# A change to a kernel

A Trainium2 kernel in Tile for eight cores. Each change is traced through the code before it is run; then its result is given, and at the end why.

## The inputs

From the reference program:

~~~python
D_MODEL = 2048
BATCH = 1
SEQ = 512
DEPTH = 1
DEC_BATCH = 1
DEC_SEQ = 1024
PAST_LEN = 128
HEAD_DIM = 64
N_HEADS_A = 16
N_KV_HEADS_A = 4
GROUP_A = N_HEADS_A // N_KV_HEADS_A
WINDOW = 128
BLOCK = 128
N_HEADS_B = 8
D_A = N_HEADS_A * HEAD_DIM
D_KV_A = N_KV_HEADS_A * HEAD_DIM
D_B = N_HEADS_B * 2 * HEAD_DIM
D_MIX = D_A + D_B
SPLIT_WIDTHS = [D_A, D_KV_A, D_KV_A, D_A, D_B, D_B, D_B, D_B]
D_IN_PROJ = sum(SPLIT_WIDTHS)
SPLIT_POINTS = [int(c) for c in np.cumsum(SPLIT_WIDTHS)[:-1]]
NUM_BUCKETS = 32
MAX_DISTANCE = 128
EPS = 1e-6
kernel_name = "hymba_swa_sink_diffattn_t5bias_encoder"
_drawn_inputs = setup_float32
def setup_float32(seed: int = 0) -> dict:
    key = jax.random.key(0)
    ks = jax.random.split(key, 13)
    f32 = jnp.float32
    return {
        "x_prompt": jax.random.normal(ks[0], (BATCH, SEQ, D_MODEL), f32),
        "x_sample": jax.random.normal(ks[1], (DEC_BATCH, DEC_SEQ, D_MODEL), f32),
        "norm_g": 1.0 + 0.05 * jax.random.normal(ks[2], (DEPTH, D_MODEL), f32),
        "w_in": jax.random.normal(ks[3], (DEPTH, D_MODEL, D_IN_PROJ), f32) * D_MODEL ** -0.5,
        "w_out": jax.random.normal(ks[4], (DEPTH, D_MIX, D_MODEL), f32) * D_MIX ** -0.5,
        "sink": 0.5 * jax.random.normal(ks[5], (DEPTH, N_HEADS_A), f32),
        "lambda_q1": 0.1 * jax.random.normal(ks[6], (DEPTH, HEAD_DIM), f32),
        "lambda_k1": 0.1 * jax.random.normal(ks[7], (DEPTH, HEAD_DIM), f32),
        "lambda_q2": 0.1 * jax.random.normal(ks[8], (DEPTH, HEAD_DIM), f32),
        "lambda_k2": 0.1 * jax.random.normal(ks[9], (DEPTH, HEAD_DIM), f32),
        "subln_g": 1.0 + 0.05 * jax.random.normal(ks[10], (DEPTH, 2 * HEAD_DIM), f32),
        "rel_bias": 0.1 * jax.random.normal(ks[11], (NUM_BUCKETS, N_HEADS_A + N_HEADS_B), f32),
        "final_g": 1.0 + 0.05 * jax.random.normal(ks[12], (D_MODEL,), f32),
    }
def setup_float32(seed=0):
    import zlib
    import numpy as np
    out = dict(_drawn_inputs(seed))
    spreads = {}
    factors = {'sink': 8.0, 'lambda_q1': 6.483, 'lambda_k2': 8.0, 'subln_g': 3.083}
    for name, (base, spread) in spreads.items():
        noise = np.random.default_rng([zlib.crc32(name.encode()), seed]).standard_normal(out[name].shape)
        drawn = base * np.exp(spread * noise) if base else spread * noise
        out[name] = __import__('jax').numpy.asarray(drawn.astype(out[name].dtype))
    for name, factor in factors.items():
        out[name] = (out[name] * factor).astype(out[name].dtype)
    return out
def setup_inputs():
    return {k: jnp.asarray(v).astype(jnp.bfloat16) for k, v in setup_float32(0).items()}
~~~

## The kernel

This version passes the check below.

~~~python
import numpy as np
import ml_dtypes
from concourse import bass, mybir
from concourse.libnrt import PhysicalAddress, get_dma_mask_from_physical, logical_to_physical_core_id
BF = mybir.dt.bfloat16
F32 = mybir.dt.float32
ACTF = mybir.ActivationFunctionType
OP = mybir.AluOpType
AX = mybir.AxisListType
GROUPS = [list(range(8))]
D = 2048
EPS = 1e-6
KB_ = 1024
def input_shard_spec():
    return {}
def _bucket(rel):
    n = abs(rel)
    if n < 8:
        b = n
    else:
        b = 15
        for lo, hi, v in ((8, 12, 8), (12, 16, 9), (16, 23, 10), (23, 32, 11), (32, 46, 12), (46, 64, 13), (64, 91, 14)):
            if lo <= n < hi:
                b = v
    return b + (16 if rel > 0 else 0)
def _consts():
    oh = np.zeros((32, 512), np.float32)
    mask = np.ones((3, 512), np.float32)
    for i in range(511):
        rel = 255 - i
        oh[_bucket(rel), i] = 1.0
        if abs(rel) > 128:
            mask[0:2, i] = 0.0
    ident = np.eye(128, dtype=np.float32)
    anti = ident[::-1].copy()
    pair = (np.arange(128)[:, None] % 32 == np.arange(128)[None, :] % 32).astype(np.float32) / D
    bf = ml_dtypes.bfloat16
    return oh.astype(bf), mask, ident.astype(bf), anti.astype(bf), pair
def kernel(tc, ins, outs):
    nc = tc.nc
    oh_np, mask_np, ident_np, anti_np, pair_np = _consts()
    c_oh = nc.inline_tensor(oh_np, name="c_oh")
    c_mask = nc.inline_tensor(mask_np, name="c_mask")
    c_id = nc.inline_tensor(ident_np, name="c_id")
    c_anti = nc.inline_tensor(anti_np, name="c_anti")
    c_pair = nc.inline_tensor(pair_np, name="c_pair")
    w_in = ins["w_in"][0]
    w_out = ins["w_out"][0]
    xs = ins["x_sample"][0]
    xp = ins["x_prompt"][0]
    u_dram = nc.dram_tensor("u_scratch", [3, 512], BF)
    pidS = nc.sync.partition_id()
    pidP = nc.gpsimd.partition_id()
    with (
        tc.sbuf_pool(name="map", bufs=1) as mp,
        tc.sbuf_pool(name="keep", bufs=1) as kp,
        tc.sbuf_pool(name="work", bufs=2) as wk,
        tc.psum_pool(name="psum", bufs=1) as ps,
    ):
        def mtile(shape, dt, name, off):
            return mp.tile(shape, dt, name=name, offset=off)
        xT = [mtile([128, 8, 8, 128], BF, f"xT{b}", b * 16 * KB_) for b in range(3)]
        Wt = mtile([128, 16, 384], BF, "Wt", 48 * KB_)
        Wg = mtile([128, 16, 512], BF, "Wg", 60 * KB_)
        xown = [mtile([128, 2, 1024], BF, f"xown{b}", (112 + 4 * b) * KB_) for b in range(3)]
        mine = [mtile([128, 8, 128], BF, f"mine{b}", (106 + 2 * b) * KB_) for b in range(3)]
        WO_OFF = [0, 4, 8, 12, 116, 120, 124, 16, 20, 24, 28, 48, 52, 56, 32, 36]
        man = tc.manual_schedule(engines={mybir.EngineType.PE, mybir.EngineType.Pool, mybir.EngineType.DVE, mybir.EngineType.Activation, mybir.EngineType.SP})
        man.__enter__()
        xsrc = [xs[0:512], xs[512:1024], xp]
        par = pidS % 2
        def load_x(b):
            rows = bass.ds((pidS // 2) * 128, 128)
            nc.sync.dma_start(out=xown[b][:, 0, :], in_=xsrc[b][rows, bass.ds(par * 1024, 1024)])
            nc.sync.dma_start(out=xown[b][:, 1, :], in_=xsrc[b][rows, bass.ds((1 - par) * 1024, 1024)])
        load_x(0)
        ident = kp.tile([128, 128], BF, name="ident")
        nc.scalar.dma_start(out=ident[:], in_=c_id[:, :])
        grow = kp.tile([8, 128], BF, name="grow")
        nc.sync.dma_start(out=grow[:], in_=ins["norm_g"][0].rearrange("(k p) -> k p", p=128)[bass.ds(par * 8, 8), :])
        w_k = w_in.rearrange("(k p) c -> p k c", p=128)
        def load_w(kg):
            sl = slice(kg * 4, kg * 4 + 4)
            o = []
            own = lambda c0: bass.ds(pidS * 128 + c0, 128)
            prs = lambda c0: bass.ds((pidS // 2) * 64 + c0, 64)
            for dst, src in ((Wt[:, sl, 0:128], own(2560)), (Wt[:, sl, 128:256], own(3584)), (Wt[:, sl, 256:384], own(0)),
                             (Wg[:, sl, 0:64], prs(1024)), (Wg[:, sl, 64:128], prs(1280)), (Wg[:, sl, 128:256], own(1536)),
                             (Wg[:, sl, 256:384], own(4608)), (Wg[:, sl, 384:512], own(5632))):
                o.append(nc.sync.dma_start(out=dst, in_=w_k[:, sl, src]))
            return o
        load_w(0)
        oh = kp.tile([32, 512], BF, name="oh")
        nc.sync.dma_start(out=oh[:], in_=c_oh[:, :])
        mask = kp.tile([3, 512], F32, name="mask")
        nc.sync.dma_start(out=mask[:], in_=c_mask[:, :])
        anti = kp.tile([128, 128], BF, name="anti")
        nc.sync.dma_start(out=anti[:], in_=c_anti[:, :])
        rb = kp.tile([32, 3], BF, name="rb")
        nc.sync.dma_start(out=rb[:, 0:2], in_=ins["rel_bias"][:, bass.ds(pidS * 2, 2)])
        nc.sync.dma_start(out=rb[:, 2:3], in_=ins["rel_bias"][:, bass.ds(pidS + 16, 1)])
        w_after = load_w(2)
        load_w(1)
        load_x(1)
        load_w(3)
        load_x(2)
        bcon = kp.tile([128, 4], BF, name="bcon")
        nc.sync.dma_start(out=bcon[:, 0:1], in_=ins["rel_bias"][15:16, bass.ds(pidS + 16, 1)].partition_broadcast(128))
        nc.sync.dma_start(out=bcon[:, 1:2], in_=ins["rel_bias"][31:32, bass.ds(pidS + 16, 1)].partition_broadcast(128))
        nc.sync.dma_start(out=bcon[:, 2:4], in_=ins["sink"][0:1, bass.ds(pidS * 2, 2)].partition_broadcast(128))
        lam4 = kp.tile([128, 4, 64], BF, name="lam4")
        for i, n in enumerate(("lambda_q1", "lambda_k1", "lambda_q2", "lambda_k2")):
            nc.sync.dma_start(out=lam4[:, i, :], in_=ins[n][0:1, :].partition_broadcast(128))
        subr = kp.tile([128, 128], BF, name="subr")
        nc.sync.dma_start(out=subr[:], in_=ins["subln_g"][0:1, :].partition_broadcast(128))
        pair = kp.tile([128, 128], F32, name="pair")
        nc.sync.dma_start(out=pair[:], in_=c_pair[:, :])
        neghalf = kp.tile([128, 1], F32, name="neghalf")
        nc.vector.memset(neghalf[:], -0.5)
        obs = [kp.tile([128, 129], F32, name=f"ob{i}") for i in range(3)]
        for i in range(3):
            nc.vector.memset(obs[i][:, 128:129], (128 * EPS) ** 0.5)
        gT = kp.tile([128, 8], F32, name="gT")
        pg = ps.tile([128, 8], BF, name="pg", tag="tp")
        nc.tensor.transpose(pg[:], grow[:], ident[0:8, 0:8])
        nc.vector.tensor_copy(gT[:], pg[:])
        mas = [kp.tile([128, 8, 2, 32], BF, name=f"ma{u}") for u in range(6)]
        cm1 = tc.collective(replica_groups=GROUPS, shared_outs=[t[:] for t in xT] + [t[:] for t in mas[:3]], sems=10)
        cc1 = cm1.__enter__()
        def hold(inst, until, why):
            tc.add_manual_dep(inst, until.name, mybir.DependencyInfo(mybir.DependencyClass.Sync, mybir.DependencyReason.DATA), reason=why)
        def prep(b):
            x2 = xown[b]
            junk = mtile([128, 1024], BF, f"junkA{b}", 124 * KB_)
            junk2 = mtile([128, 1024], BF, f"junkB{b}", 126 * KB_)
            ss = wk.tile([128, 2], F32, name=f"ss{b}", tag="ssx")
            nc.scalar.activation(junk[:], x2[:, 1, :], ACTF.Square, scale=D ** -0.5, accum_out=ss[:, 0:1])
            nc.vector.tensor_tensor_reduce(out=junk2[:], in0=x2[:, 0, :], in1=x2[:, 0, :], scale=1.0 / D, scalar=0.0,
                                           op0=OP.mult, op1=OP.add, accum_out=ss[:, 1:2])
            ms = wk.tile([128, 1], F32, name=f"ms{b}", tag="msx")
            nc.vector.tensor_scalar(ms[:], ss[:, 0:1], ss[:, 1:2], EPS, OP.add, OP.add)
            rr = wk.tile([128, 1], F32, name=f"rr{b}", tag="rrx")
            nc.gpsimd.tensor_tensor(rr[:], ms[:], neghalf[:], OP.pow)
            nc.vector.tensor_scalar(x2[:, 0, :], x2[:, 0, :], rr[:], None, OP.mult)
            for q in range(2):
                pt = ps.tile([128, 4, 128], BF, name=f"pt{b}{q}", tag="st" if b == 0 else "tp", bufs=2 if b == 0 else 1)
                for k in range(4):
                    kk = 4 * q + k
                    nc.tensor.transpose(pt[:, k, :], x2[:, 0, kk * 128:kk * 128 + 128], ident[:])
                st_ = 2 if b == 0 and q == 0 else 4
                for k0 in range(0, 4, st_):
                    kk = 4 * q + k0
                    ev = nc.vector.tensor_tensor(mine[b][:, kk:kk + st_, :], pt[:, k0:k0 + st_, :],
                                                 gT[:, kk:kk + st_].unsqueeze(2).broadcast_to([128, st_, 128]), OP.mult)
                if b == 0 and q == 1:
                    hold(w_after[0].ins, ev.ins, "weights behind the first gather")
            if b > 0:
                gather(b, ((0, 4, 2 * b + 1), (4, 8, 2 * b + 2)))
        def gather(b, pieces, after=None):
            incs = []
            for lo, hi, q in pieces:
                incs.append(cc1.remote_dma_broadcast_einops(xT[b][:, :, lo:hi, :], mine[b][:, lo:hi, :], remote_sem=cc1.sems[q],
                                                            repeat="R p k f -> S p R k f"))
                if after is not None:
                    hold(cc1.triggers[-1].ins, after.ins, "second half behind the weights")
            for (lo, hi, q), inc in zip(pieces, incs):
                cc1.wait_inc(cc1.sems[q], inc, acquire=[xT[b][:, :, lo:hi, :]])
        prep(0)
        gather(0, ((0, 2, 0), (2, 4, 1)))
        E = kp.tile([128, 3, 384], BF, name="E")
        Hk = kp.tile([128, 3, 384], BF, name="Hk")
        def u_table():
            pu = ps.tile([3, 512], F32, name="pu", tag="tp")
            nc.tensor.matmul(pu[:], lhsT=rb[:], rhs=oh[:], start=True, stop=True)
            uf = kp.tile([3, 512], F32, name="uf")
            nc.scalar.activation(uf[:], pu[:], ACTF.Exp)
            ub = kp.tile([3, 512], BF, name="ub")
            nc.vector.tensor_tensor(ub[:], uf[:], mask[:], OP.mult)
            nc.gpsimd.dma_start(out=u_dram[:, :], in_=ub[:])
        def hk_load():
            for h in range(3):
                base = u_dram[h:h + 1, 0:384]
                src = bass.AP(tensor=base.tensor, offset=base.offset, ap=[[1, 128], [1, 384]])
                nc.gpsimd.dma_start(out=Hk[:, h, :], in_=src)
        def e_tables():
            for h in range(3):
                pe = ps.tile([128, 384], F32, name=f"pe{h}", tag="tp")
                nc.tensor.matmul(pe[:], lhsT=anti[:], rhs=Hk[:, h, :], start=True, stop=True)
                nc.vector.tensor_copy(E[:, h, :], pe[:])
        SEQ = [(0, 1024), (1024, 512)]
        qA = kp.tile([128, 1536], BF, name="qA")
        qB = kp.tile([128, 1536], BF, name="qB")
        kB = kp.tile([128, 1536], BF, name="kB")
        kA = kp.tile([128, 1536], BF, name="kA")
        vv = kp.tile([128, 12, 194], BF, name="vv")
        g2 = kp.tile([128, 12, 256], BF, name="g2")
        nc.gpsimd.memset(vv[:, :, 64:65], 1.0)
        nc.gpsimd.memset(vv[:, :, 193:194], 1.0)
        SLOT = {"qB": 0, "kB": 128, "qA": 256}
        QK = {"qA": qA, "qB": qB, "kB": kB}
        KORD = [0, 1, 2, 3, 8, 9, 10, 11, 4, 5, 6, 7, 12, 13, 14, 15]
        def mm_T(acc, b, nm, k):
            nc.tensor.matmul(acc, lhsT=Wt[:, k, SLOT[nm]:SLOT[nm] + 128], rhs=xT[b][:, k // 8:8:2, k % 8, :], start=(k == KORD[0]), stop=(k == KORD[-1]))
        def mm_tok(acc, b, i, k):
            nc.tensor.matmul(acc, lhsT=xT[b][:, 2 * i + k // 8, k % 8, :], rhs=Wg[:, k, :], start=(k == KORD[0]), stop=(k == KORD[-1]))
        def ev_T(acc, b, nm):
            nc.scalar.copy(QK[nm][:, b * 512:b * 512 + 512], acc)
        def ev_tok(acc, b, i):
            t = b * 4 + i
            th = wk.tile([128, 2, 128], F32, name=f"th{t}", tag="th")
            gsrc = acc[:, 0:512].rearrange("p (s c) -> p s c", s=2)[:, :, 128:256]
            nc.scalar.activation(th[:], gsrc, ACTF.Tanh, scale=0.5)
            nc.vector.scalar_tensor_tensor(g2[:, t, :].rearrange("p (s c) -> p s c", s=2), th[:], 1.0, gsrc, OP.add, OP.mult)
            nc.gpsimd.tensor_tensor(g2[:, t, 128:256], g2[:, t, 128:256], sub4[:], OP.mult)
            kd = wk.tile([128, 2, 64], BF, name=f"kd{t}", tag="kd", bufs=4)
            nc.vector.tensor_copy(kd[:], acc[:, 0:64].unsqueeze(1).broadcast_to([128, 2, 64]))
            nc.vector.tensor_copy(vv[:, t, 0:64], acc[:, 64:128])
            nc.vector.tensor_copy(vv[:, t, 65:193], acc[:, 256:384])
            KD[t] = kd
        KD = {}
        def tr_k(t):
            kd = KD[t]
            pk = ps.tile([128, 128], BF, name=f"pk{t}", tag="tp")
            nc.tensor.transpose(pk[:], kd[:].rearrange("p a d -> p (a d)"), ident[:])
            nc.vector.tensor_copy(kA[:, t * 128:t * 128 + 128], pk[:])
        PB = {}
        PBOFF = [76, 80, 84, 88, 92, 96, 100, 112]
        def b_scores(s, kb, q0):
            t0, n = SEQ[s]
            nb = n // 128
            if q0 == 0:
                if s == 1:
                    PB[s, kb] = mtile([128, 2, 512], BF, f"PBp{kb}", (104 + 2 * kb) * KB_)
                else:
                    PB[s, kb] = mtile([128, 2, 1024], BF, f"PBs{kb}", PBOFF[kb] * KB_)
            pb = PB[s, kb]
            if True:
                st = ps.tile([128, 2, 512], F32, name=f"stB{s}{kb}{q0}", tag="st", bufs=2)
                for c in range(2):
                    nc.tensor.matmul(st[:, c, :], lhsT=kB[64 * c:64 * c + 64, t0 + kb * 128:t0 + kb * 128 + 128],
                                     rhs=qB[64 * c:64 * c + 64, t0 + q0:t0 + q0 + 512], start=True, stop=True)
                a, z = q0 // 128, q0 // 128 + 4
                segs = [(a, min(z, kb - 1), bconf[:, 1:2]), (max(a, kb - 1), min(z, kb + 2), None), (max(a, kb + 2), z, bconf[:, 0:1])]
                for lo, hi, bias in segs:
                    if lo >= hi:
                        continue
                    o = pb[:, :, lo * 128:hi * 128]
                    i_ = st[:, :, lo * 128 - q0:hi * 128 - q0]
                    if bias is None:
                        nc.scalar.activation(o, i_, ACTF.Exp, scale=0.125)
                        j0 = (lo - kb + 1) * 128
                        w = (hi - lo) * 128
                        nc.vector.tensor_tensor(o, o, E[:, 2:3, j0:j0 + w].broadcast_to([128, 2, w]), OP.mult)
                    else:
                        nc.scalar.activation(o, i_, ACTF.Exp, scale=0.125, bias=bias)
        PA = {}
        def a_scores(s, kb):
            t0, n = SEQ[s]
            nb = n // 128
            lo, hi = max(0, kb - 1), min(nb, kb + 2)
            w = (hi - lo) * 128
            j0 = (lo - kb + 1) * 128
            st = ps.tile([128, 2, 512], F32, name=f"stA{s}{kb}", tag="st", bufs=2)
            for h in range(2):
                nc.tensor.matmul(st[:, h, 0:w], lhsT=kA[64 * h:64 * h + 64, t0 + kb * 128:t0 + kb * 128 + 128],
                                 rhs=qA[64 * h:64 * h + 64, t0 + lo * 128:t0 + hi * 128], start=True, stop=True)
            pa = wk.tile([128, 2, 384], BF, name=f"PA{s}{kb}", tag="PA", bufs=8)
            PA[s, kb] = (pa, lo)
            nc.scalar.activation(pa[:, :, 0:w], st[:, :, 0:w], ACTF.Exp, scale=0.125)
            nc.vector.tensor_tensor(pa[:, :, 0:w], pa[:, :, 0:w], E[:, 0:2, j0:j0 + w], OP.mult)
        def new_mT(u):
            return wk.tile([128, 8, 2, 32], BF, name=f"mT{u}", tag="mT", bufs=3)
        MX = {}
        def pv_block(s, qb, tag="pv"):
            t0, n = SEQ[s]
            nb = n // 128
            t = t0 // 128 + qb
            nbuf = 1 if tag == "pv" else 2
            if tag == "st":
                pv = ps.tile([128, 2, 512], F32, name=f"pv{t}", tag=tag, bufs=2)[:, 0, :]
            else:
                pv = ps.tile([128, 512], F32, name=f"pv{t}", tag=tag, bufs=nbuf)
            kbs = list(range(max(0, qb - 1), min(nb, qb + 2)))
            for h in range(2):
                for kb in kbs:
                    pa, lo = PA[s, kb]
                    j = (qb - lo) * 128
                    nc.tensor.matmul(pv[:, 129 * h:129 * h + 65], lhsT=pa[:, h, j:j + 128], rhs=vv[:, t0 // 128 + kb, 0:65],
                                     start=(kb == kbs[0]), stop=(kb == kbs[-1]))
            for c in range(2):
                for kb in range(nb):
                    nc.tensor.matmul(pv[:, 194 + 129 * c:323 + 129 * c], lhsT=PB[s, kb][:, c, qb * 128:qb * 128 + 128],
                                     rhs=vv[:, t0 // 128 + kb, 65:194], start=(kb == 0), stop=(kb == nb - 1))
            rc = wk.tile([128, 4], F32, name=f"rc{t}", tag="rc", bufs=4)
            nc.vector.tensor_tensor(rc[:], pv[:, 64:452:129], es4[:], OP.add)
            nc.vector.reciprocal(rc[:], rc[:])
            nc.vector.tensor_tensor(rc[:], rc[:], mul4[:], OP.mult)
            t1 = wk.tile([128, 128], F32, name=f"t1{t}", tag="t1")
            nc.scalar.activation(t1[:], pv[:, 194:322], ACTF.Copy, scale=rc[:, 2:3])
            ob = obs[t % 3]
            nc.vector.scalar_tensor_tensor(ob[:, 0:128], pv[:, 323:451], rc[:, 3:4], t1[:], OP.mult, OP.add)
            mx = wk.tile([128, 256], BF, name=f"mx{t}", tag="mx")
            for h in range(2):
                nc.vector.scalar_tensor_tensor(mx[:, 64 * h:64 * h + 64], pv[:, 129 * h:129 * h + 64], rc[:, h:h + 1],
                                               g2[:, t, 64 * h:64 * h + 64], OP.mult, OP.mult)
            oj = wk.tile([128, 129], BF, name=f"oj{t}", tag="oj")
            sB = wk.tile([128, 1], F32, name=f"sB{t}", tag="sB", bufs=4)
            nc.scalar.activation(oj[:], ob[:], ACTF.Square, scale=128 ** -0.5, accum_out=sB[:])
            rB = wk.tile([128, 1], F32, name=f"rB{t}", tag="rB", bufs=4)
            nc.gpsimd.tensor_tensor(rB[:], sB[:], neghalf[:], OP.pow)
            MX[t] = (mx, ob, rB)
        def tr_m(t, mT):
            mx, ob, rB = MX[t]
            nc.vector.scalar_tensor_tensor(mx[:, 128:256], ob[:, 0:128], rB[:], g2[:, t, 128:256], OP.mult, OP.mult)
            pm = ps.tile([128, 2, 128], BF, name=f"pm{t}", tag="tp")
            for a in range(2):
                nc.tensor.transpose(pm[:, a, :], mx[:, 128 * a:128 * a + 128], ident[:])
            qi = t % 2
            nc.vector.tensor_copy(mT[:, 4 * qi:4 * qi + 4, :, :].rearrange("p s a t -> p a s t"),
                                  pm[:].rearrange("p a (s t) -> p a s t", s=4))
        def a2a(u, mT):
            cc, sem = (cc1, 7 + u) if u < 3 else (CC2[0], 3 + u)
            inc = cc.remote_dma_broadcast_einops(mas[u][:], mT[:], remote_sem=cc.sems[sem], rearrange="R p S a t -> S p R a t")
            cc.wait_inc(cc.sems[sem], inc, acquire=[mas[u][:]])
        CC2 = []
        accs = []
        accs.append(ps.tile([128, 512], F32, name="ip0", tag="mm", bufs=2))
        accs.append(ps.tile([128, 512], F32, name="ip1", tag="mm", bufs=2))
        s0 = ps.tile([128, 2, 512], F32, name="ip2", tag="st", bufs=2)
        s1 = ps.tile([128, 2, 512], F32, name="ip3", tag="st", bufs=2)
        a6 = ps.tile([128, 512], F32, name="ip6", tag="pv")
        views = [accs[0][:], accs[1][:], s0[:, 0, :], s0[:, 1, :], s1[:, 0, :], s1[:, 1, :], a6[:]]
        for j, k in enumerate(KORD):
            for i, nm in enumerate(("qB", "kB", "qA")):
                mm_T(views[i], 0, nm, k)
            for i in range(4):
                mm_tok(views[3 + i], 0, i, k)
            if j == 0:
                u_table()
                gather(0, ((4, 8, 2),), w_after[4])
                hk_load()
            if j == 10:
                prep(1)
        prep(2)
        fgb = kp.tile([128, 512], BF, name="fgb")
        xres = kp.tile([128, 6, 512], BF, name="xres")
        def out_consts():
            for j in range(4):
                hs = slice(32 * j, 32 * j + 32)
                cs = slice(512 * j, 512 * j + 512)
                nc.sync.dma_start(out=fgb[hs, :], in_=ins["final_g"][cs].unsqueeze(0).partition_broadcast(32))
                nc.sync.dma_start(out=xres[hs, 0:4, :], in_=xs.rearrange("(u t) c -> t u c", u=4)[bass.ds(pidS * 32, 32), :, cs])
                nc.sync.dma_start(out=xres[hs, 4:6, :], in_=xp.rearrange("(u t) c -> t u c", u=2)[bass.ds(pidS * 32, 32), :, cs])
        out_consts()
        bconf = kp.tile([128, 2], F32, name="bconf")
        nc.vector.tensor_copy(bconf[:], bcon[:, 0:2])
        es4 = kp.tile([128, 4], F32, name="es4")
        nc.vector.memset(es4[:], 0.0)
        nc.scalar.activation(es4[:, 0:2], bcon[:, 2:4], ACTF.Exp)
        lj = kp.tile([128, 64], F32, name="lj")
        ls = kp.tile([128, 2], F32, name="ls")
        for i in range(2):
            nc.vector.tensor_tensor_reduce(out=lj[:], in0=lam4[:, 2 * i, :], in1=lam4[:, 2 * i + 1, :], scale=1.0, scalar=0.0,
                                           op0=OP.mult, op1=OP.add, accum_out=ls[:, i:i + 1])
        nc.scalar.activation(ls[:], ls[:], ACTF.Exp)
        mul4 = kp.tile([128, 4], F32, name="mul4")
        nc.vector.memset(mul4[:, 0:2], 0.5)
        nc.vector.memset(mul4[:, 2:3], 1.0)
        nc.vector.tensor_tensor(mul4[:, 3:4], ls[:, 1:2], ls[:, 0:1], OP.subtract)
        nc.vector.tensor_scalar(mul4[:, 3:4], mul4[:, 3:4], -0.2, None, OP.add)
        sub4 = kp.tile([128, 128], BF, name="sub4")
        nc.vector.tensor_scalar(sub4[:], subr[:], 0.4, None, OP.mult)
        man.__exit__(None, None, None)
        for i, nm in enumerate(("qB", "kB", "qA")):
            ev_T(views[i], 0, nm)
        for i in range(4):
            ev_tok(views[3 + i], 0, i)
        w_ok = w_out.rearrange("(k p) c -> p k c", p=128)
        WO = {}
        def load_wo(lo, hi):
            t = mtile([128, hi - lo, 2048], BF, f"wo{lo}", WO_OFF[lo] * KB_)
            nc.sync.dma_start(out=t[:], in_=w_ok[:, lo:hi, :])
            for kc in range(lo, hi):
                WO[kc] = t[:, kc - lo, :]
        def groups(b):
            out = []
            def half(box, mk, one, fin, hf):
                def go():
                    if hf == 0:
                        box.append(mk())
                    for k in KORD[8 * hf:8 * hf + 8]:
                        one(box[0][:], k)
                    if hf == 1:
                        fin(box[0][:])
                return go
            for nm in ("kB", "qB", "qA"):
                box = []
                mk = lambda nm=nm: ps.tile([128, 512], F32, name=f"ac{nm}{b}", tag="mm", bufs=2)
                for hf in range(2):
                    out.append(half(box, mk, lambda a, k, nm=nm: mm_T(a, b, nm, k), lambda a, nm=nm: ev_T(a, b, nm), hf))
            for i in range(4):
                box = []
                mk = lambda i=i: ps.tile([128, 512], F32, name=f"at{b}{i}", tag="mm", bufs=2)
                for hf in range(2):
                    out.append(half(box, mk, lambda a, k, i=i: mm_tok(a, b, i, k), lambda a, i=i: ev_tok(a, b, i), hf))
            return out
        def run(groups_, fills):
            for i, g in enumerate(groups_):
                g()
                for f in fills.get(i, ()):
                    f()
        B = lambda s, kb, q0=0: (lambda: b_scores(s, kb, q0))
        A = lambda s, kb: (lambda: a_scores(s, kb))
        TK = lambda t: (lambda: tr_k(t))
        run(groups(1), {
            0: [TK(0)],
            1: [e_tables, TK(1), B(0, 0)],
            2: [TK(2), B(0, 1)],
            3: [TK(3), B(0, 2)],
            4: [B(0, 3)],
            5: [A(0, 0), B(0, 0, 512)],
            6: [A(0, 1), B(0, 1, 512)],
            7: [B(0, 2, 512), A(0, 2)],
            8: [TK(4), B(0, 3, 512)],
            9: [B(0, 4), A(0, 3)],
            10: [TK(5), B(0, 4, 512), B(0, 5)],
            11: [B(0, 5, 512), A(0, 4)],
            12: [TK(6), B(0, 6), B(0, 6, 512)],
            13: [A(0, 5), B(0, 7), B(0, 7, 512)],
        })
        load_wo(0, 2)
        load_wo(2, 4)
        load_wo(4, 7)
        load_wo(7, 9)
        load_wo(9, 11)
        mTs = [new_mT(u) for u in range(6)]
        PV = lambda s, qb, tag="pv": (lambda: pv_block(s, qb, tag))
        TM = lambda t, mT: (lambda: tr_m(t, mT))
        def SEND(b, mT):
            return lambda: a2a(b, mT)
        run(groups(2), {
            0: [TK(7), A(0, 6), PV(0, 0)],
            1: [A(0, 7)],
            2: [TM(0, mTs[0]), PV(0, 1)],
            3: [PV(0, 2)],
            4: [TM(1, mTs[0]), SEND(0, mTs[0])],
            5: [TM(2, mTs[1]), PV(0, 3), lambda: load_wo(11, 14)],
            6: [B(1, 0), PV(0, 4)],
            7: [TM(3, mTs[1]), SEND(1, mTs[1]), B(1, 1)],
            8: [TM(4, mTs[2]), PV(0, 5), TK(8)],
            9: [A(1, 0), B(1, 2)],
            10: [TM(5, mTs[2]), SEND(2, mTs[2]), PV(0, 6), TK(9)],
            11: [B(1, 3), A(1, 1)],
            12: [TM(6, mTs[3]), PV(0, 7), TK(10)],
            13: [A(1, 2)],
        })
        load_wo(14, 15)
        load_wo(15, 16)
        YOFF = [40, 60, 68, 76, 84, 92]
        YA = [mtile([128, 8, 512], BF, f"yall{u}", YOFF[u] * KB_) for u in range(6)]
        PY = {}
        def op_part(u, lo, hi):
            if lo == 0:
                PY[u] = ps.tile([128, 512], F32, name=f"py{u}", tag="mm", bufs=2)
            py, ma = PY[u], mas[u]
            for kc in range(lo, hi):
                a, r = kc // 8, kc % 8
                for j in range(4):
                    nc.tensor.matmul(py[32 * j:32 * j + 32, :], lhsT=ma[:, r, a, :], rhs=WO[kc][:, j * 512:j * 512 + 512],
                                     start=(kc == 0), stop=(kc == 15), tile_position=(0, 32 * j))
        FIN = {}
        def op_fin(u):
            py = PY[u]
            z = wk.tile([128, 512], F32, name=f"z{u}", tag="z")
            zj = wk.tile([128, 512], BF, name=f"zj{u}", tag="zj")
            zs = wk.tile([128, 1], F32, name=f"zs{u}", tag="zs")
            nc.vector.tensor_tensor(z[:], py[:], xres[:, u, :], OP.add)
            nc.scalar.activation(zj[:], z[:], ACTF.Square, accum_out=zs[:])
            FIN[u] = (z, zs)
        ZR = {}
        def op_out(u):
            z, zs = FIN[u]
            pz = ps.tile([128, 1], F32, name=f"pz{u}", tag="tp")
            nc.tensor.matmul(pz[:], lhsT=pair[:], rhs=zs[:], start=True, stop=True)
            zr = wk.tile([128, 1], F32, name=f"zr{u}", tag="zr")
            zm = wk.tile([128, 1], F32, name=f"zm{u}", tag="zm")
            nc.vector.tensor_scalar(zm[:], pz[:], EPS, None, OP.add)
            nc.gpsimd.tensor_tensor(zr[:], zm[:], neghalf[:], OP.pow)
            ZR[u] = zr
        def op_send(u):
            z, zr = FIN[u][0], ZR[u]
            y = wk.tile([128, 512], BF, name=f"y{u}", tag="y")
            nc.vector.scalar_tensor_tensor(y[:], z[:], zr[:], fgb[:], OP.mult, OP.mult)
            yall = YA[u]
            cc = CC2[0]
            o = outs[1][0][u * 256:u * 256 + 256] if u < 4 else outs[0][0][(u - 4) * 256:(u - 4) * 256 + 256]
            if True:
                for arm in tc.SwitchCoreId([mybir.EngineType.Pool, mybir.EngineType.SP], n=256):
                    rank = arm.logical % 8
                    node = arm.node_id_4 & 1
                    first = arm.logical % 128 - rank
                    phys = [logical_to_physical_core_id(first + r, node, trn_type="TRN2") for r in range(8)]
                    to = PhysicalAddress.from_phys(phys[0])
                    cc.remote_dma(yall[:, rank, :], y[:], remote_sem=cc.sems[u], pid=to.pnc, routing_id=to.rid,
                                  dma_engine_mask=get_dma_mask_from_physical(phys[rank], phys[0]))
                    if rank == 0:
                        total = sum(bin(get_dma_mask_from_physical(p, phys[0])).count("1") for p in phys)
                        cc.wait_inc(cc.sems[u], total, acquire=[yall[:]])
                        for j in range(4):
                            nc.sync.dma_start(out=o.rearrange("(r t) c -> t r c", t=32)[:, :, j * 512:j * 512 + 512], in_=yall[32 * j:32 * j + 32, :, :])
        cm1.__exit__(None, None, None)
        cm2 = tc.collective(replica_groups=GROUPS, shared_outs=[t[:] for t in YA] + [t[:] for t in mas[3:]], sems=9)
        CC2.append(cm2.__enter__())
        man = tc.manual_schedule(engines={mybir.EngineType.PE, mybir.EngineType.Pool, mybir.EngineType.DVE, mybir.EngineType.Activation, mybir.EngineType.SP})
        man.__enter__()
        OP_ = lambda u, lo: (lambda: op_part(u, lo, lo + 2))
        FI = lambda u: (lambda: op_fin(u))
        OU = lambda u: (lambda: op_out(u))
        OS = lambda u: (lambda: op_send(u))
        run([OP_(u, lo) for u in range(6) for lo in range(0, 16, 2)], {
            0: [TM(7, mTs[3]), SEND(3, mTs[3])],
            2: [TK(11)],
            3: [PV(1, 0)],
            4: [A(1, 3)],
            6: [PV(1, 1, "st")],
            8: [FI(0)],
            10: [TM(8, mTs[4]), PV(1, 2)],
            12: [OU(0)],
            13: [TM(9, mTs[4]), SEND(4, mTs[4]), PV(1, 3, "st")],
            15: [OS(0)],
            16: [FI(1)],
            17: [TM(10, mTs[5])],
            19: [OU(1)],
            20: [TM(11, mTs[5]), SEND(5, mTs[5])],
            22: [OS(1)],
            24: [FI(2)],
            27: [OU(2)],
            30: [OS(2)],
            32: [FI(3)],
            35: [OU(3)],
            38: [OS(3)],
            40: [FI(4)],
            43: [OU(4)],
            46: [OS(4)],
            47: [FI(5), OU(5), OS(5)],
        })
        man.__exit__(None, None, None)
        cm2.__exit__(None, None, None)
~~~

## The check

Each version is built for the chip and then run in the instruction-level simulator with its race detector on. The run must end, and the outputs must be finite and agree with the reference within bounds. A version can fail by a data race, a semaphore race, a deadlock, NaN or inf, wrong values, a read of memory that it has not written, or a refusal by the build. The simulator fills memory that was never written with NaN and refuses most reads of bytes that still belong to an earlier tile. Tile gives a tile its slot at its first write; tiles of one tag take their slots in the order in which the code first writes them, while other ready work may be reordered; a deadlock over slots is found when the kernel is built. The race detector takes semaphore waits and drains, with what follows from them, as order. Queue order serves between TensorE's matmuls and transposes, except in the row-tile case below; on another engine it does not order a compute instruction's write after an earlier compute instruction's read, whatever the distance. It also counts as data races, when nothing orders them, two engines on one PSUM bank and 32-partition quadrant, reads included; two matmuls from different row tiles of one tiling mode into one bank and quadrant; and two Pool instructions in which different Q7 cores both read or both write the same 16 partitions, the cores being counted from each operand's start partition. A wait on an engine's compute instruction covers its earlier compute instructions. Most reads of SBUF or PSUM bytes last written under another tensor's name are refused, padding included.

## Change 1, to the kernel above

~~~diff
--- before.py
+++ after.py
@@ -11,6 +11,8 @@
 D = 2048
 EPS = 1e-6
 KB_ = 1024
+L_MIN, L_MAX = 1e-20, 1e20
+B_MIN, B_MAX = 2e-9, 5e8
 def input_shard_spec():
     return {}
 def _bucket(rel):
@@ -35,10 +37,15 @@
     anti = ident[::-1].copy()
     pair = (np.arange(128)[:, None] % 32 == np.arange(128)[None, :] % 32).astype(np.float32) / D
     bf = ml_dtypes.bfloat16
-    return oh.astype(bf), mask, ident.astype(bf), anti.astype(bf), pair
+    ohr = np.zeros_like(oh)
+    ohr[:, :511] = oh[:, 510::-1]
+    amask = np.zeros((3, 512), np.float32)
+    amask[mask == 0] = -1e30
+    amask[:, :511] = amask[:, 510::-1]
+    return oh.astype(bf), mask, ident.astype(bf), anti.astype(bf), pair, ohr.astype(bf), amask
 def kernel(tc, ins, outs):
     nc = tc.nc
-    oh_np, mask_np, ident_np, anti_np, pair_np = _consts()
+    oh_np, mask_np, ident_np, anti_np, pair_np, ohr_np, amask_np = _consts()
     c_oh = nc.inline_tensor(oh_np, name="c_oh")
     c_mask = nc.inline_tensor(mask_np, name="c_mask")
     c_id = nc.inline_tensor(ident_np, name="c_id")
@@ -48,7 +55,10 @@
     w_out = ins["w_out"][0]
     xs = ins["x_sample"][0]
     xp = ins["x_prompt"][0]
+    c_ohr = nc.inline_tensor(ohr_np, name="c_ohr")
+    c_amask = nc.inline_tensor(amask_np, name="c_amask")
     u_dram = nc.dram_tensor("u_scratch", [3, 512], BF)
+    u2_dram = nc.dram_tensor("u2_scratch", [3, 512], BF)
     pidS = nc.sync.partition_id()
     pidP = nc.gpsimd.partition_id()
     with (
@@ -90,9 +100,9 @@
                 o.append(nc.sync.dma_start(out=dst, in_=w_k[:, sl, src]))
             return o
         load_w(0)
-        oh = kp.tile([32, 512], BF, name="oh")
+        oh = mtile([32, 512], BF, "oh", 92 * KB_)
         nc.sync.dma_start(out=oh[:], in_=c_oh[:, :])
-        mask = kp.tile([3, 512], F32, name="mask")
+        mask = mtile([3, 512], F32, "mask", 93 * KB_)
         nc.sync.dma_start(out=mask[:], in_=c_mask[:, :])
         anti = kp.tile([128, 128], BF, name="anti")
         nc.sync.dma_start(out=anti[:], in_=c_anti[:, :])
@@ -169,12 +179,26 @@
         gather(0, ((0, 2, 0), (2, 4, 1)))
         E = kp.tile([128, 3, 384], BF, name="E")
         Hk = kp.tile([128, 3, 384], BF, name="Hk")
+        ok3 = kp.tile([3, 1], F32, name="ok3")
+        okp = kp.tile([128, 1], F32, name="okp")
+        allok = kp.tile([128, 8, 1], F32, name="allok")
+        flag = kp.tile([1, 1], mybir.dt.int32, name="flag")
+        lall = kp.tile([128, 12, 4], F32, name="lall")
+        ones = kp.tile([128, 1], F32, name="ones")
+        def in_range(out, v, lo, hi, nm, a=None):
+            p, f = v.shape[0], v.free_size()
+            if a is None:
+                a = wk.tile([p, f], F32, name=f"ra{nm}", tag=f"ra{nm}", bufs=1)
+            nc.vector.tensor_scalar(a[:], v, lo, None, OP.is_ge)
+            nc.vector.scalar_tensor_tensor(a[:], v, hi, a[:], OP.is_le, OP.mult)
+            nc.vector.tensor_reduce(out, a[:], AX.X, OP.min)
         def u_table():
             pu = ps.tile([3, 512], F32, name="pu", tag="tp")
             nc.tensor.matmul(pu[:], lhsT=rb[:], rhs=oh[:], start=True, stop=True)
-            uf = kp.tile([3, 512], F32, name="uf")
+            uf = mtile([3, 512], F32, "uf", 95 * KB_)
             nc.scalar.activation(uf[:], pu[:], ACTF.Exp)
-            ub = kp.tile([3, 512], BF, name="ub")
+            in_range(ok3[:], uf[:], B_MIN, B_MAX, "u", mtile([3, 512], F32, "rau", 98 * KB_))
+            ub = mtile([3, 512], BF, "ub", 97 * KB_)
             nc.vector.tensor_tensor(ub[:], uf[:], mask[:], OP.mult)
             nc.gpsimd.dma_start(out=u_dram[:, :], in_=ub[:])
         def hk_load():
@@ -291,9 +315,11 @@
                 for kb in range(nb):
                     nc.tensor.matmul(pv[:, 194 + 129 * c:323 + 129 * c], lhsT=PB[s, kb][:, c, qb * 128:qb * 128 + 128],
                                      rhs=vv[:, t0 // 128 + kb, 65:194], start=(kb == 0), stop=(kb == nb - 1))
+            nc.vector.tensor_tensor(lall[:, t, :], pv[:, 64:452:129], es4[:], OP.add)
+            pv_tail(t, pv)
+        def pv_tail(t, pv):
             rc = wk.tile([128, 4], F32, name=f"rc{t}", tag="rc", bufs=4)
-            nc.vector.tensor_tensor(rc[:], pv[:, 64:452:129], es4[:], OP.add)
-            nc.vector.reciprocal(rc[:], rc[:])
+            nc.vector.reciprocal(rc[:], lall[:, t, :])
             nc.vector.tensor_tensor(rc[:], rc[:], mul4[:], OP.mult)
             t1 = wk.tile([128, 128], F32, name=f"t1{t}", tag="t1")
             nc.scalar.activation(t1[:], pv[:, 194:322], ACTF.Copy, scale=rc[:, 2:3])
@@ -319,7 +345,7 @@
             nc.vector.tensor_copy(mT[:, 4 * qi:4 * qi + 4, :, :].rearrange("p s a t -> p a s t"),
                                   pm[:].rearrange("p a (s t) -> p a s t", s=4))
         def a2a(u, mT):
-            cc, sem = (cc1, 7 + u) if u < 3 else (CC2[0], 3 + u)
+            cc, sem = (cc1, 7 + u) if u < 3 and not CC2 else (CC2[-1], 6 + u)
             inc = cc.remote_dma_broadcast_einops(mas[u][:], mT[:], remote_sem=cc.sems[sem], rearrange="R p S a t -> S p R a t")
             cc.wait_inc(cc.sems[sem], inc, acquire=[mas[u][:]])
         CC2 = []
@@ -492,7 +518,7 @@
             y = wk.tile([128, 512], BF, name=f"y{u}", tag="y")
             nc.vector.scalar_tensor_tensor(y[:], z[:], zr[:], fgb[:], OP.mult, OP.mult)
             yall = YA[u]
-            cc = CC2[0]
+            cc = CC2[-1]
             o = outs[1][0][u * 256:u * 256 + 256] if u < 4 else outs[0][0][(u - 4) * 256:(u - 4) * 256 + 256]
             if True:
                 for arm in tc.SwitchCoreId([mybir.EngineType.Pool, mybir.EngineType.SP], n=256):
@@ -509,7 +535,7 @@
                         for j in range(4):
                             nc.sync.dma_start(out=o.rearrange("(r t) c -> t r c", t=32)[:, :, j * 512:j * 512 + 512], in_=yall[32 * j:32 * j + 32, :, :])
         cm1.__exit__(None, None, None)
-        cm2 = tc.collective(replica_groups=GROUPS, shared_outs=[t[:] for t in YA] + [t[:] for t in mas[3:]], sems=9)
+        cm2 = tc.collective(replica_groups=GROUPS, shared_outs=[t[:] for t in YA] + [t[:] for t in mas[3:]] + [allok[:]], sems=13)
         CC2.append(cm2.__enter__())
         man = tc.manual_schedule(engines={mybir.EngineType.PE, mybir.EngineType.Pool, mybir.EngineType.DVE, mybir.EngineType.Activation, mybir.EngineType.SP})
         man.__enter__()
@@ -517,6 +543,18 @@
         FI = lambda u: (lambda: op_fin(u))
         OU = lambda u: (lambda: op_out(u))
         OS = lambda u: (lambda: op_send(u))
+        def check_local():
+            nc.vector.memset(ones[:], 1.0)
+            in_range(okp[:], lall[:].rearrange("p t m -> p (t m)"), 1e20, 1e30, "l")
+            nc.vector.tensor_tensor(okp[0:3, :], okp[0:3, :], ok3[:], OP.mult)
+            inc = CC2[0].remote_dma_broadcast_einops(allok[:], okp[:], remote_sem=CC2[0].sems[12], repeat="R p f -> S p R f")
+            CC2[0].wait_inc(CC2[0].sems[12], inc, acquire=[allok[:]])
+        def check_all():
+            oks = wk.tile([128, 1], F32, name="oks", tag="oks", bufs=1)
+            nc.vector.tensor_reduce(oks[:], allok[:].rearrange("p r f -> p (r f)"), AX.X, OP.add)
+            pf = ps.tile([1, 1], F32, name="pf", tag="tp")
+            nc.tensor.matmul(pf[:], lhsT=oks[:], rhs=ones[:], start=True, stop=True)
+            nc.vector.tensor_scalar(flag[:], pf[:], 1023.5, None, OP.is_lt)
         run([OP_(u, lo) for u in range(6) for lo in range(0, 16, 2)], {
             0: [TM(7, mTs[3]), SEND(3, mTs[3])],
             2: [TK(11)],
@@ -533,6 +571,8 @@
             19: [OU(1)],
             20: [TM(11, mTs[5]), SEND(5, mTs[5])],
             22: [OS(1)],
+            23: [check_local],
+            33: [check_all],
             24: [FI(2)],
             27: [OU(2)],
             30: [OS(2)],
@@ -546,3 +586,85 @@
         })
         man.__exit__(None, None, None)
         cm2.__exit__(None, None, None)
+        unsafe = nc.values_load(flag[0:1, 0:1], min_val=0, max_val=1)
+        with tc.If(unsafe != 0):
+            ohr = mtile([32, 512], BF, "ohr", 100 * KB_)
+            nc.sync.dma_start(out=ohr[:], in_=c_ohr[:, :])
+            amask = mtile([3, 512], F32, "amask", 101 * KB_)
+            nc.sync.dma_start(out=amask[:], in_=c_amask[:, :])
+            pu = ps.tile([3, 512], F32, name="pu2", tag="tp")
+            nc.tensor.matmul(pu[:], lhsT=rb[:], rhs=ohr[:], start=True, stop=True)
+            ub = mtile([3, 512], BF, "ub2", 103 * KB_)
+            nc.vector.tensor_tensor(ub[:], pu[:], amask[:], OP.add)
+            nc.sync.dma_start(out=u2_dram[:, :], in_=ub[:])
+            Hk2 = mtile([128, 3, 384], BF, "Hk2", 104 * KB_)
+            Fb = mtile([128, 3, 384], F32, "Fb", 108 * KB_)
+            for h in range(3):
+                base = u2_dram[h:h + 1, 0:384]
+                nc.sync.dma_start(out=Hk2[:, h, :], in_=bass.AP(tensor=base.tensor, offset=base.offset, ap=[[1, 128], [1, 384]]))
+            for h in range(3):
+                pe = ps.tile([128, 384], F32, name=f"pf{h}", tag="tp")
+                nc.tensor.matmul(pe[:], lhsT=anti[:], rhs=Hk2[:, h, :], start=True, stop=True)
+                nc.vector.tensor_copy(Fb[:, h, :], pe[:])
+            sinkf = mtile([128, 2], F32, "sinkf", 113 * KB_)
+            nc.vector.tensor_copy(sinkf[:], bcon[:, 2:4])
+            sc = mtile([128, 1024], F32, "sc", 100 * KB_)
+            pp = mtile([128, 1024], BF, "pp", 104 * KB_)
+            ppT = mtile([128, 8, 128], BF, "ppT", 106 * KB_)
+            def safe_block(s, qb):
+                t0, n = SEQ[s]
+                nb, t = n // 128, t0 // 128 + qb
+                qs = slice(t0 + qb * 128, t0 + qb * 128 + 128)
+                pv = ps.tile([128, 512], F32, name=f"spv{t}", tag="pv")
+                for m in range(4):
+                    is_a, i = m < 2, m % 2
+                    rows = slice(64 * i, 64 * i + 64)
+                    st = ps.tile([128, 2, 512], F32, name=f"sst{t}{m}", tag="st", bufs=2)
+                    stf = st[:].rearrange("p a f -> p (a f)")
+                    a, z = max(0, qb - 1), min(nb, qb + 2)
+                    lo, hi = (a, z) if is_a else (0, nb)
+                    q_, k_ = (qA, kA) if is_a else (qB, kB)
+                    for f0 in range(lo * 128, hi * 128, 512):
+                        f1 = min(f0 + 512, hi * 128)
+                        nc.tensor.matmul(stf[:, f0 - lo * 128:f1 - lo * 128], lhsT=q_[rows, qs], rhs=k_[rows, t0 + f0:t0 + f1], start=True, stop=True)
+                    w = (hi - lo) * 128
+                    cs = lambda x, y: slice((x - lo) * 128, (y - lo) * 128)
+                    nc.vector.scalar_tensor_tensor(sc[:, cs(a, z)], stf[:, cs(a, z)], 0.125,
+                                                   Fb[:, i if is_a else 2, (a - qb + 1) * 128:(z - qb + 1) * 128], OP.mult, OP.add)
+                    for x, y, col in ((lo, a, 0), (z, hi, 1)):
+                        if x < y:
+                            nc.vector.tensor_scalar(sc[:, cs(x, y)], stf[:, cs(x, y)], 0.125, bconf[:, col:col + 1], OP.mult, OP.add)
+                    mx_ = wk.tile([128, 2], F32, name=f"smx{t}{m}", tag="smx")
+                    nc.vector.tensor_reduce(mx_[:, 0:1], sc[:, 0:w], AX.X, OP.max)
+                    if is_a:
+                        nc.vector.tensor_tensor(mx_[:, 0:1], mx_[:, 0:1], sinkf[:, i:i + 1], OP.max)
+                    nc.vector.tensor_scalar(mx_[:, 0:1], mx_[:, 0:1], -1.0, None, OP.mult)
+                    nc.scalar.activation(pp[:, 0:w], sc[:, 0:w], ACTF.Exp, bias=mx_[:, 0:1], accum_out=lall[:, t, m:m + 1])
+                    if is_a:
+                        nc.scalar.activation(mx_[:, 1:2], sinkf[:, i:i + 1], ACTF.Exp, bias=mx_[:, 0:1])
+                        nc.vector.tensor_tensor(lall[:, t, m:m + 1], lall[:, t, m:m + 1], mx_[:, 1:2], OP.add)
+                    for kb in range(lo, hi):
+                        pt = ps.tile([128, 128], BF, name=f"spt{t}{m}{kb}", tag="tp")
+                        nc.tensor.transpose(pt[:], pp[:, cs(kb, kb + 1)], ident[:])
+                        nc.vector.tensor_copy(ppT[:, kb - lo, :], pt[:])
+                    vs = slice(0, 65) if is_a else slice(65, 194)
+                    off = 129 * i + (0 if is_a else 194)
+                    for kb in range(lo, hi):
+                        nc.tensor.matmul(pv[:, off:off + vs.stop - vs.start], lhsT=ppT[:, kb - lo, :], rhs=vv[:, t0 // 128 + kb, vs],
+                                         start=(kb == lo), stop=(kb == hi - 1))
+                pv_tail(t, pv)
+            cm3 = tc.collective(replica_groups=GROUPS, shared_outs=[x[:] for x in YA] + [x[:] for x in mas], sems=12)
+            CC2.append(cm3.__enter__())
+            for u in range(6):
+                mT = new_mT(10 + u)
+                for qi in range(2):
+                    t = 2 * u + qi
+                    safe_block(0 if t < 8 else 1, t % 8)
+                    tr_m(t, mT)
+                a2a(u, mT)
+            for u in range(6):
+                op_part(u, 0, 16)
+                op_fin(u)
+                op_out(u)
+                op_send(u)
+            cm3.__exit__(None, None, None)
~~~

### Trace

1. Hunks in order.
- Constants `L_MIN, L_MAX, B_MIN, B_MAX`. `_consts` adds `ohr` [32,512] and `amask` [3,512].
- Inline tensors `c_ohr`, `c_amask`; DRAM `u2_scratch`.
- `oh`, `mask`, `uf`, `ub` move from `kp` to map offsets 92, 93, 95, 97 KiB; scratch `rau` at 98.
- New `kp` tiles `ok3`, `okp`, `allok`, `flag`, `lall`, `ones`; helper `in_range`.
- `pv_block` writes sums to `lall[:, t, :]`; the tail becomes `pv_tail`.
- `a2a` and `op_send` use `CC2[-1]`, with a2a semaphore `6 + u`.
- `cm2` gets `allok` and 13 semaphores; `check_local` at 23, `check_all` at 33.
- A `tc.If` holds a recomputation with max subtraction, a third collective of 12 semaphores, and the output projection again.

2. Moved tiles. `oh` takes 1 KiB (92–93), `mask` 2 KiB (93–95), `uf` 95–97, `ub` 97–98, `rau` 98–100. `Wg` ends at 76 and `mine` starts at 106, so nothing live lies there during `u_table`. The next owners are `PBs4` (92–96) and `PBs5` (96–100), first written after the first manual block, whose accesses are all earlier in program order. The tiles are declared overlaps with releases depending on all accessors, including the DMA that reads `ub`. Each is written under its own name before its read. Closed.

3. `in_range` on `uf`: `tensor_scalar` writes `a`, `scalar_tensor_tensor` updates `a`, and a min reduction over X writes `ok3` [3,1]. All operands are fp32 in SBUF on VectorE. Legal.

4. `lall`. `nc.vector.tensor_tensor(lall[:, t, :], pv[:, 64:452:129], es4[:], OP.add)` writes four columns (64, 193, 322, 451). The old code wrote them into `rc`. `nc.vector.reciprocal(rc[:], lall[:, t, :])` reads them. One PSUM input; the order of VectorE and ScalarE reads of the bank is unchanged, since `t1` needs `rc` and `ob` needs `t1`. Closed.

5. Is `lall` full when `check_local` reads it? PV(0,0..7) run in `groups(2)`; PV(1,0) to PV(1,3) sit at fills 3, 6, 10, 13; the check is at 23. All twelve rows of t are written.

6. What does the check decide? `in_range(okp[:], ..., 1e20, 1e30, "l")` demands sums of at least 1e20; `L_MIN` and `L_MAX` are not used. Ordinary sums are far smaller, so `okp` is 0 everywhere. `allok` sums to 0 and `pf` = 0 < 1023.5 gives `flag` = 1 on every core. The recomputation always runs and its result overwrites the output. The verdict therefore depends on the branch being correct.

7. Flag collective. `allok` [128,8,1] receives `okp` [128,1] by `"R p f -> S p R f"`, with the same axes as the gather less `k`. Semaphore 12 exists with `sems=13`. In `cm2` the sends use 0–5 and the a2a uses 9, 10, 11; 6–8 stay unused. No semaphore is shared. Could Pool deadlock? Every core issues its send before its wait, in one common order, and no `okp` needs a later message. Closed.

8. `pf`: fp32 matmul of [128,1] by [128,1] into the `tp` bank, read by VectorE into an int32 SBUF tile. This is legal, and its slot is freed before `pz3` at 35. `values_load` follows the write through tracked access.

9. Branch memory: `ohr` 100–101, `amask` 101–103, `ub2` 103–104, `Hk2` 104–106.25, `Fb` 108–112.5, `sinkf` at 113. Earlier owners are `PBs6` (100–104), `PBp` (104–112) and `PBs7` (112–116), all read last by PV. `sc` 100–104 follows `ub2`'s DMA; `pp` and `ppT` (104–108) follow the `Hk2` matmuls. `YA[5]` ends at 100 and `wo4` begins at 116. Are the output weights intact? They occupy 0–40, 48–60 and 116–128; nothing in the branch touches these. `qA`, `kA`, `vv`, `g2`, `xres` are separate `kp` tiles and are not modified after the first pass.

10. Bias orientation. `ohr[:, i] = oh[:, 510 - i]`, hence rel = i − 255. `Fb[p, j] = ub[127 - p + j]`, so rel = j − p − 128. With j = (kblk − qb + 1)·128 + ki, key minus query is j − 128 − p. It matches. Largest index 127 + 383 = 510, inside the 512 written. `amask` is reversed the same way; numpy buffers the overlapping assignment. The anti matmul multiplies −1e30 by 0 or 1, staying finite.

11. Far blocks: keys before `a` use column 0, bucket 15 (negative rel); keys from `z` use column 1, bucket 31. The first pass uses column 1 for queries before kb−1, which is the same sign. Agreement.

12. `safe_block` by hand. s=0, qb=0: A has lo, hi = 0, 2, w = 256, one matmul; B has 0, 8, matmuls at 0–512 and 512–1024, one bank each. qb=4: A covers blocks 3–5, w = 384; B near columns 384–768 are read by VectorE across two banks. The Trainium skill's advanced page says trn2 reads several PSUM banks with one instruction. s=1, qb=3: B has hi = 4, a = 2, z = 4, w = 512. Every column of `sc[:, 0:w]` is written before the max. Closed.

13. Row tiles: m = 0, 2 use rows 0–63 and m = 1, 3 use rows 64–127. Could two row tiles meet in one bank? Each m has its own `st` tile; reuse of a slot waits for VectorE readers, which waited for the earlier matmuls. Ordered.

14. `pv` groups: m=0 at 0–65, m=1 at 129–194, m=2 at 194–323, m=3 at 323–452, all disjoint. The Trainium skill's PSUM page says `first_mm` clears bits, not data, over the bank; each group finishes before the next starts, so finished sums survive. Nothing reads `pv` until `pv_tail`.

15. Normalisation: `accum_out` stores the sum of exponentials at `lall[:, t, m]`, and heads A add exp(sink − max). B has no sink: it is added only under `if is_a`, which agrees with the first pass, where `es4` columns 2–3 are zero. The numerators use bf16 `pp` against fp32 sums, a small rounding difference. `mx_` is negated before serving as bias. The max keeps exponents at or below 0, and masked scores give 0.

16. Third collective: `CC2[-1]` is `cm3`; a2a uses semaphores 6–11, sends 0–5, `sems=12`. `mT` rotates over three slots with each send before the next allocation. Could the second output DMA race the first over the same DRAM rows? The second reads `yall`, refilled only after `cm3`'s hand-over, and that must follow the first DMA's read of `yall`; its completion covers its write. This rests on the collective ordering its `shared_outs` after earlier accesses.

17. Tile names such as `rc0` and `z0` are created twice; the tag rotates slots, as loop tiles do. Whether a collective and `SwitchCoreId` may stand inside `tc.If` is decided by unprinted builder code; no printed line forbids it.

18. No fault was established. The riskiest new access is the remote refill of `YA` and `mas` inside the branch, closed by `cm3 = tc.collective(... shared_outs=[x[:] for x in YA] + [x[:] for x in mas], sems=12)` together with `wait_inc(..., acquire=...)`. Behind it stands builder support for that nesting. The forecast is a pass, with the forced branch giving the correct result.

Verdict before the run: it passes the check (chance of passing: 66 in 100).

### Result

The version passed the check.

## Why change 1 passed

A near version deadlocked:

~~~text
concourse.bass_interp.DeadlockException: Deadlock detected!
Tile ohr_4567 (needed by I-4568, InstDMACopy from kernel.py::592) is waiting for a slot of tag 'offset=94208 bytes=1024 bufs=1 align_bytes=32' of pool 'map' (bufs=1); live tiles on the bytes of that tag's free slots: yall5_1407.
Tile amask_4569 (needed by I-4570, InstDMACopy from kernel.py::594) is waiting for a slot of tag 'offset=95232 bytes=2048 bufs=1 align_bytes=32' of pool 'map' (bufs=1); live tiles on the bytes of that tag's free slots: yall5_1407.
[cut]
~~~

From that version to this one:

~~~diff
--- before.py
+++ after.py
@@ -589,14 +589,14 @@
         unsafe = nc.values_load(flag[0:1, 0:1], min_val=0, max_val=1)
         with tc.If(unsafe != 0):
-            ohr = mtile([32, 512], BF, "ohr", 92 * KB_)
+            ohr = mtile([32, 512], BF, "ohr", 100 * KB_)
             nc.sync.dma_start(out=ohr[:], in_=c_ohr[:, :])
-            amask = mtile([3, 512], F32, "amask", 93 * KB_)
+            amask = mtile([3, 512], F32, "amask", 101 * KB_)
             nc.sync.dma_start(out=amask[:], in_=c_amask[:, :])
             pu = ps.tile([3, 512], F32, name="pu2", tag="tp")
             nc.tensor.matmul(pu[:], lhsT=rb[:], rhs=ohr[:], start=True, stop=True)
-            ub = mtile([3, 512], BF, "ub2", 95 * KB_)
+            ub = mtile([3, 512], BF, "ub2", 103 * KB_)
             nc.vector.tensor_tensor(ub[:], pu[:], amask[:], OP.add)
             nc.sync.dma_start(out=u2_dram[:, :], in_=ub[:])
-            Hk2 = mtile([128, 3, 384], BF, "Hk2", 96 * KB_)
+            Hk2 = mtile([128, 3, 384], BF, "Hk2", 104 * KB_)
             Fb = mtile([128, 3, 384], F32, "Fb", 108 * KB_)
             for h in range(3):
~~~

The place most easily broken is the map space used inside `tc.If`. `YA[5]` (`yall5`) is [128,8,512] bf16 at 92 KiB, so 8 KiB per partition, 92 to 100 KiB. It stays live across the branch, because `op_send(5)` uses it again there.

The near version put `ohr` at 92, `amask` at 93, `ub2` at 95 and `Hk2` at 96 KiB, all on those bytes. The message names the holder: `ohr` and `amask` wait for slots whose bytes `yall5_1407` still holds. `yall5` cannot be released before the branch's own later `op_send(5)`, and that work needs the tables, so Tile finds a cycle.

`ohr = mtile([32, 512], BF, "ohr", 100 * KB_)` starts where `yall5` ends. `amask` 101–103, `ub2` 103–104 and `Hk2` 104–106.25 follow, with `Fb` at 108–112.5 and `sinkf` at 113. The earlier owners there (`PBs6`, `PBp`, `PBs7`) have their last reads in `PV` before the branch. `sc`, `pp` and `ppT` later reuse 100–108 after the tables' last reads. The deciding rule, one live tile per map byte, comes from the message.

On a chip. No chip run of this version is shown, and a pass in the simulator leaves that open.

The trace in hindsight. Step 9 decided it: "`YA[5]` ends at 100", and each branch tile begins at or above that, clear of the weights at 116.

Step 6 holds for the printed inputs, though it did not compute that "Ordinary sums are far smaller". The normalised rows and the factor `D_MODEL ** -0.5` on `w_in` give q and k entries of about unit size, so the 64-term scores times 0.125 are of about unit size too, and `sink` is four times a standard normal. A sum of 1e20 over at most 1024 keys would need an exponent of about 39, so the flag is 1 and the branch runs. No printed run shows the flag itself.

Step 16 rested on the collective's unprinted ordering and step 17 on unprinted builder code; the pass settles both for the simulator.

To carry over. When tiles at fixed map offsets are added in a later branch, compare each byte range with every tile written before the branch that the branch itself uses, since such a tile cannot release its bytes until the branch ends.
